# A change to a kernel

A Trainium2 kernel in raw Bass. Each change is traced through the code before it is run; then its result is given, and at the end why.

## The inputs

From the reference program:

~~~python
D_MODEL = 1024
BATCH = 1
SEQ = 256
DEPTH = 2
N_MIXERS = 2
N_MOBA = (DEPTH + 1) // 2
N_GDN = DEPTH // 2
MOBA_HEAD_DIM = 128
MOBA_HEADS = D_MODEL // MOBA_HEAD_DIM
MOBA_WIDTH = MOBA_HEADS * MOBA_HEAD_DIM
MOBA_BLOCK = 256
MOBA_TOP_K = 3
MOBA_Q_CHUNK = 64
MOBA_IN = 4 * MOBA_WIDTH
GDN_HEAD_DIM = 128
GDN_HEADS = D_MODEL // GDN_HEAD_DIM
GDN_WIDTH = GDN_HEADS * GDN_HEAD_DIM
GDN_CONV = 4
GDN_CHUNK = 64
GDN_IN = 4 * GDN_WIDTH + 2 * GDN_HEADS
DEEPNORM_ALPHA = (2.0 * DEPTH) ** 0.25
DEEPNORM_BETA = (8.0 * DEPTH) ** -0.25
LN_EPS = 1e-5
RMS_EPS = 1e-6
L2_EPS = 1e-6
ADA_INIT_SCALE = 0.1
NEG = -1e30
DEPTH_2 = 1
F32 = jnp.float32
EPS = 1e-6
MEM_LEN = 256
GRID_W = 64
CONV_W = 3
ML_HEADS = 4
ML_HEAD_DIM = 128
ML_WIDTH = ML_HEADS * ML_HEAD_DIM
ML_CHUNK = 64
NA_HEADS = 8
NA_HEAD_DIM = 64
NA_WIDTH = NA_HEADS * NA_HEAD_DIM
NA_WIN_ROWS_MAX = 8
NA_WIN_COLS = 16
XA_HEADS = 4
XA_HEAD_DIM = 128
XA_WIDTH = XA_HEADS * XA_HEAD_DIM
N_BRANCHES = 3
D_FF = 2816
def setup_inputs(seed=0):
    out = dict(first_inputs(seed))
    for name, value in second_inputs(seed + 1).items():
        if name != "x":
            out[name + "_2"] = value
    return out
def setup_inputs(seed=0):
    import zlib
    import numpy as np
    out = dict(_drawn_inputs(seed))
    spreads = {}
    factors = {'ln_g': 3.083,
     'gdn_norm_w': 25.836,
     'b_ml_igate_2': 64.0,
     'b_ml_conv_2': 21.582,
     'ml_norm_g_2': 19.131,
     'na_rpb_2': 28.637,
     'mem_norm_g_2': 8.0,
     'b_merge_gate_2': 8.0,
     'b_ffn_conv_2': 20.674,
     'ln_b': 4.091,
     'ffn_norm_g_2': 5.72}
    for name, (base, spread) in spreads.items():
        noise = np.random.default_rng([zlib.crc32(name.encode()), seed]).standard_normal(out[name].shape)
        drawn = base * np.exp(spread * noise) if base else spread * noise
        out[name] = __import__('jax').numpy.asarray(drawn.astype(out[name].dtype))
    for name, factor in factors.items():
        out[name] = (out[name] * factor).astype(out[name].dtype)
    return out
~~~

## The kernel

This version passes the check below. Parts that the changes do not touch are left out, as marked.

~~~python
from contextlib import ExitStack
import numpy as np
import concourse.bass as bass
from concourse import mybir
F32 = mybir.dt.float32
F32R = mybir.dt.float32r
ALU = mybir.AluOpType
ACT = mybir.ActivationFunctionType
X = mybir.AxisListType.X
P = 128
D = 1024
KT = D // P
S = 256
NEG = -1e30
DEPTH = 2
ALPHA = (2.0 * DEPTH) ** 0.25
LN_EPS = 1e-5
EPS = 1e-6
FF = 2816
FT = FF // P
UNIT = 8
GROUP = 4
PAIR = 2
RAW = 4
ADA = 48
LEVELS = 7
STAGES = [("moba_in", 32), ("moba_out", 8), ("gdn_in", 32), ("gdn_out", 8),
          ("mem_kv", 8), ("w_in", 32), ("merge", 24), ("branch", 12), ("w_out", 8), ("ffn_up", 44),
          ("ffn_down", FT)]
FIRST = {}
_n = 0
for _name, _count in STAGES:
    FIRST[_name] = _n
    _n += _count
# ... lines 35 to 43 stand in the diff
COUNT = dict(STAGES)
# ... lines 45 to 52 stand in the diff
          ("merge_b", 24), ("ffn_norm", 8), ("ffn_conv", 66), ("ffn_conv_b", 22),
          ("a_log", 1), ("dt_bias", 1), ("b_ig", 1), ("b_fg", 1)]
PCOL = {}
# ... lines 56 to 62 left out
CCOL = {}
# ... lines 64 to 68 left out
ML_ROWS = 36
def build(nc, io):
    ctx = ExitStack()
    with ctx:
        _program(nc, io, ctx)
def _program(nc, io, ctx):
# ... lines 75 to 81 stand in the diff
        ("_centred", "_scaled", "_x"): [("ln0", KT), ("ln1", KT)],
# ... lines 83 to 90 left out
    for kinds, order in turns.items():
        for kind in kinds:
            at = 0
# ... lines 94 to 97 left out
    def sem(name):
        name = shared.get(name, name)
        if name not in sems:
            sems[name] = ctx.enter_context(nc.semaphore(name))
        return sems[name]
    def after(name, n):
        return sem(name), n + start.get(name, 0)
# ... lines 105 to 107 left out
    in_hi = sb("in_hi", [P, FT, S], F32R)
    in_lo = sb("in_lo", [P, FT, S], F32R)
    x_t = sb("x_t", [P, KT, S])
    proj = sb("proj", [P, 32, S])
# ... lines 112 to 115 left out
    cs = sb("cs", [P, KT])
    mod = sb("mod", [P, 2, 24])
    stat = sb("stat", [P, 2, S])
    ln_bias = sb("ln_bias", [P, 2, KT])
    rows = sb("rows", [ML_ROWS, 6, S])
# ... lines 121 to 123 left out
    small = sb("small", [P, 2, 16])
    work = sb("work", [P, 5 * 1024])
    memkv = sb("memkv", [P, 8, S])
    mem_vnat = sb("mem_vnat", [P, 2, 4 * P])
    ps = ctx.enter_context(nc.psum_tensor("ps", [P, 8, 512], F32))
    def area(at, *shape, of=work):
        v = of[:, at:at + int(np.prod(shape))]
# ... lines 131 to 141 stand in the diff
    fbuf = [area(2048 + 512 * u, 2, S) for u in range(2)]
    eb = [area(2048, 4, S), area(1024, 4, S)]
    ml_vnat = area(0, 2, 4 * P)
    wsum = area(3584, 2, S)
# ... lines 146 to 160 left out
    y_nat = proj[:, 0:KT, :].rearrange("p (t a) b -> p t (a b)", t=2)
# ... lines 162 to 165 left out
    ones = consts[:, CCOL["fw"]:CCOL["fw"] + P]
# ... lines 167 to 169 left out
    def param(name, k=0, n=1, rows_=P):
        return params[0:rows_, PCOL[name] + k:PCOL[name] + k + n]
# ... lines 172 to 174 left out
    def half(bank, k):
        return ps[:, bank, k * S:(k + 1) * S]
    def flat(t):
        return t.rearrange("p a b -> p (a b)")
    loaded, hi_done, lo_done, unit_done, taken = (sem(n) for n in
        ("pair_loaded", "unit_hi", "unit_lo", "unit_multiplied", "bank_taken"))
    def all_taken(name, n=None):
        return GROUP + FIRST[name] + (COUNT[name] if n is None else n)
    block = ctx.enter_context(nc.Block())
    @block.sync
    def _(sp):
        sp.dma_start(params[:], io["params"]).then_inc(sem("params_in"), 16)
        def load(g, src, i=None):
            at = 0 if i is None else i
            if i is not None or g >= RAW:
                sp.wait_ge(lo_done, at * RAW * PAIR + PAIR * (g - RAW + 1))
            sp.dma_start(raw[:, g % RAW, :], src).then_inc(sem(f"slot_in{g % RAW}"), 16)
            if i is not None or g >= 2:
                sp.wait_ge(sem(f"slot_in{(g - 2) % RAW}"), at * 16 + 16 * ((g - 2) // RAW + 1))
                sp.sem_inc(loaded, 1)
# ... lines 195 to 203 left out
        for g in range(2):
            load(g, io["moba_first"][g])
        load(2, io["ada_first"][0])
        sp.dma_start(x_t[:], io["x_t"]).then_inc(sem("x_in"), 16)
        for g in range(3, 10):
# ... lines 209 to 215 stand in the diff
            if start == 0:
                sp.dma_start(consts[:], io["consts"]).then_inc(sem("consts_in"), 16)
# ... lines 218 to 234 stand in the diff
            load_stage(name, head, (pairs - head) // RAW * RAW)
            done = head + (pairs - head) // RAW * RAW
            load_stage(name, done, pairs - done)
        for g in (137, 138):
            sp.wait_ge(sem(f"slot_in{g % RAW}"), 16 * (g // RAW + 1))
            sp.sem_inc(loaded, 1)
# ... lines 241 to 246 left out
    def _(pe):
# ... lines 248 to 300 left out
        def keep_warm(n, bank):
            for _ in range(n):
                pe.matmul(half(bank, 0), ident, consts[:, 0:S], start=True, stop=True)
        def sum_tiles(out, src, ready, name, tiles=KT):
            for k in range(tiles):
                pe.wait_ge(*after(ready, k + 1))
                mm = pe.matmul(out, ones, src[:, k, :], start=(k == 0), stop=(k == tiles - 1))
            mm.then_inc(sem(name), 1)
        def transposes(src, tiles, banks, name, per_bank=2):
# ... lines 310 to 359 left out
        def add_partitions(chunks, name):
            for c in chunks:
                for n in range(KT):
                    mm = pe.matmul(ps[:, 7, c * KT + n:c * KT + n + 1], acc[:, c, n * P:(n + 1) * P], ones[:, 0:1],
                                   start=True, stop=True)
            mm.then_inc(sem(name), 1)
# ... lines 366 to 396 left out
        for p in range(KT):
            ada_products(p)
            if p == 1:
                pe.wait_ge(lo_done, 3)
# ... lines 401 to 404 left out
        pe.wait_ge(lo_done, 4)
        unit(3)
# ... lines 407 to 414 stand in the diff
            for c in range(2):
                mm = pe.transpose(ps[:, bank, c * P:(c + 1) * P], proj[:, 24 + t, c * P:(c + 1) * P], ident)
# ... lines 417 to 432 left out
        high_tile("in1", 7, base=8)
# ... lines 434 to 449 stand in the diff
            mm = pe.matmul(ps[0:40, 6, 0:S], gdn_wg[:, k, :], h_t[:, k, :], start=(k == 0), stop=(k == KT - 1))
        mm.then_inc(sem("gdn_gates"), 1)
        project("gdn_in", None, first_group=1, groups=5)
# ... lines 453 to 471 left out
        for n in range(8):
            u = n % GROUP
            pe.wait_ge(lo_done, LOADED["gdn_in"] + 24 + n + 1)
            pe.wait_ge(taken, FIRST["gdn_in"] + 24 + n + 1)
# ... lines 476 to 483 stand in the diff
        pe.wait_ge(*after("gdn_silu", 6))
        pe.wait_ge(taken, all_taken("gdn_in"))
        for sg in range(2):
# ... lines 487 to 575 left out
            for q, c, p, j, t0, t1 in each():
# ... lines 577 to 580 left out
                if q % 2:
# ... lines 582 to 594 stand in the diff
        first_units("w_in", "in5")
        for k in range(KT):
            mm = pe.matmul(ps[0:64 + ML_ROWS, 6, 0:S], ml_wg[:, k, :], h_t[:, k, :], start=(k == 0), stop=(k == KT - 1))
        mm.then_inc(sem("ml_gates"), 1)
        project("w_in", None, first_group=1, groups=3)
        pe.wait_ge(taken, all_taken("w_in", 16))
# ... lines 601 to 650 left out
        pe.wait_ge(taken, all_taken("w_in", 28))
        transposes(proj[:, 24:28, :], 4, (4, 5), "na_v")
        pe.wait_ge(*after("ml_hsq", 4))
        for h in range(4):
# ... lines 655 to 661 stand in the diff
        attention("na", 8, lambda h: proj[64 * (h % 2):64 * (h % 2) + 64, 16 + h // 2, :],
# ... lines 663 to 665 left out
        pe.wait_ge(taken, all_taken("w_in"))
# ... lines 667 to 682 left out
        def seed(n):
            pe.wait_ge(taken, all_taken("w_out", n + 1))
            for t in range(2):
                pe.matmul(ps[:, 4 + 2 * t + n // 4, (n % 4) * P:(n % 4 + 1) * P], x_t[:, n, t * P:(t + 1) * P], ident,
# ... lines 687 to 696 stand in the diff
        def down(k, t):
# ... lines 698 to 718 left out
    def _(act):
        act_in = [0]
        def link(ins):
            act_in[0] += 1
            ins.then_inc(sem("act_chain"), 1)
            act.wait_ge(*after("act_chain", act_in[0]))
# ... lines 725 to 734 left out
        def high(name, n):
            if FIRST[name] + n >= GROUP:
                act.wait_ge(unit_done, FIRST[name] + n - GROUP + 1)
            high_part(place(name, n), n % GROUP)
# ... lines 739 to 746 left out
        def plain(dst):
            def evac(i, u):
                act.copy(dst[:, bass.ds(i * GROUP + u, 1), :], ps[:, u:u + 1, 0:S]).then_inc(taken, 1)
            return evac
        def split(tag, tiles, src, ready, ready_at, base=0):
            for k in range(tiles):
# ... lines 753 to 770 stand in the diff
        act.wait_ge(*after("params_in", 16))
        act.activation(cs[:], param("c", 0, 8), ACT.Silu).then_inc(sem("cs_ready"), 1)
        act.wait_ge(*after("cs_ready", 1))
        for n in range(GROUP):
            high("moba_in", n)
        for k in range(KT):
            act.wait_ge(sem("ada_rows"), k + 1)
            if k >= 2:
# ... lines 779 to 785 stand in the diff
            act.copy(dst, half(n % GROUP, 0)).then_inc(taken, 1)
# ... lines 787 to 795 left out
        def attention(name, heads, finish, beside=None, round_next=None):
            for h in range(heads + 1):
                if h < heads:
                    act.wait_ge(*after(f"{name}_max", h + 1))
                    for qt in range(2):
                        act.activation(lg[name][h % 2][:, qt, :], lg[name][h % 2][:, qt, :], ACT.Exp,
                                       bias=small[:, 0, 4 * (h % 2) + qt:4 * (h % 2) + qt + 1],
# ... lines 803 to 840 left out
        def moba_finish(h):
            act.wait_ge(*after("moba_out", h + 1))
            act.copy(in_hi[:, 8 + h, :], gated[h % 2]).then_inc(sem("in1_hi"), 1)
# ... lines 844 to 846 left out
        for n in range(KT):
            high("moba_out", n + GROUP)
        squares("ln0", x_t, "ln0_centred")
        root("ln0", LN_EPS)
# ... lines 851 to 857 stand in the diff
                act.copy(in_hi[:, k - 1, :], h_t[:, k - 1, :]).then_inc(sem("in2_hi"), 1)
        def evac_conv(i, u):
            act.wait_ge(*after("conv_free", i * GROUP + (u + 1)))
            act.copy(cin[u][:, 3:3 + S], ps[:, u, 0:S])
            act.activation(proj[:, bass.ds(i * GROUP + u, 1), :], ps[:, u:u + 1, 0:S], ACT.Copy,
                           scale=params[:, bass.ds(i * GROUP + (PCOL["gdn_conv"] + 72 + u), 1)]).then_inc(taken, 1)
        act.wait_ge(*after("ln0_x", KT))
        project("gdn_in", evac_conv, groups=1)
        act.activation(gexp[0:8, 2, 0:1], param("a_log", 0, 1, 8), ACT.Exp).then_inc(sem("gdn_a"), 1)
        act.wait_ge(*after("gdn_gates", 1))
        act.activation(rows[0:8, 3, :], ps[32:40, 6, 0:S], ACT.Sigmoid).then_inc(sem("gdn_rows"), 1)
        act.wait_ge(*after("gdn_z", 1))
        link(act.activation(rows[0:8, 1, :], rows[0:8, 0, :], ACT.Abs))
        link(act.activation(rows[0:8, 1, :], rows[0:8, 1, :], ACT.Exp, scale=-1.0))
        act.activation(rows[0:8, 1, :], rows[0:8, 1, :], ACT.Ln, bias=1.0).then_inc(sem("gdn_ln"), 1)
        project("gdn_in", evac_conv, first_group=1, groups=5)
# ... lines 874 to 888 stand in the diff
        act.copy(gcol[:].rearrange("p a b c -> p (a b c)"), ps[:, 6, 0:32]).then_inc(sem("gdn_col_done"), 1)
        act.wait_ge(*after("gdn_col_done", 1))
        act.activation(gexp[:, 1, :], gcol[:, 0, 1, :], ACT.Exp).then_inc(sem("gdn_e1"), 1)
        for sg in range(2):
# ... lines 893 to 929 left out
            for q in range(2):
# ... lines 931 to 938 stand in the diff
        for n in range(KT):
            high("gdn_out", n + GROUP)
            if n == 3:
                root("mem", EPS)
            if n in (4, 5):
                for k in range(4 * (n - 4), 4 * (n - 3)):
                    act.wait_ge(*after("mem_h", k + 1))
                    act.copy(in_hi[:, 8 + k, :], h_t[:, k, :]).then_inc(sem("in4_hi"), 1)
# ... lines 947 to 991 left out
        for h in range(4):
# ... lines 993 to 999 left out
            act.copy(flat(pt["ml"]), ps[:, 7, :]).then_inc(sem("ml_pt"), 1)
            if h < 3:
                stream("w_in", 22 + 3 * h, proj[:, 22 + 3 * h, :])
            act.wait_ge(*after("ml_pv", h + 1))
# ... lines 1004 to 1011 stand in the diff
            act.wait_ge(*after(f"{name}_pv", h + 1))
            p0 = rows_ * (h % 2) if rows_ == 64 else 0
            t = h // 2 if rows_ == 64 else h
            act.copy(in_hi[p0:p0 + rows_, base + t, :], ps[p0:p0 + rows_, 7, 0:S]).then_inc(sem(f"{name}_high"), 1)
        def gate(n):
            act.wait_ge(unit_done, FIRST["merge"] + n + 1)
            act.activation(proj[:, n, :], half(n % GROUP, 0), ACT.Identity, bias=param("merge_b", n)).then_inc(taken, 1)
# ... lines 1019 to 1025 left out
        act.wait_ge(taken, all_taken("merge"))
        for b in range(3):
            act.activation(proj[:, 8 * b:8 * b + 8, :], proj[:, 8 * b:8 * b + 8, :], ACT.Sigmoid).then_inc(sem("gates"), 1)
        act.wait_ge(taken, all_taken("merge"))
        for n in range(COUNT["branch"]):
            high("branch", n + GROUP)
        split("in7", KT, lambda k: h_t[:, k, :], "merged", lambda k: 9 + k // 2)
        root_table()
        for n in range(KT):
            high("w_out", n + GROUP)
            act.wait_ge(taken, all_taken("w_out", n + 1))
            square("ffn", x_t, n)
        root("ffn", EPS, (3, 1))
        split("in8", KT, lambda k: h_t[:, k, :], "ffn_h", lambda k: k + 1)
        def ffn(i, base):
            first = FIRST["ffn_up"] + GROUP * base
            for m in range(2):
                act.wait_ge(unit_done, i * GROUP + (first + 2 * m + 1))
                act.wait_ge(*after("ffn_pair_free", i * 2 + (2 * base + m + 1)))
                act.copy(cin[m][:, 1:1 + S], ps[:, 2 * m, 0:S]).then_inc(taken, 1)
                act.wait_ge(unit_done, i * GROUP + (first + 2 * m + 2))
                act.copy(fbuf[m][:, 1, :], ps[:, 2 * m + 1, 0:S]).then_inc(taken, 1)
# ... lines 1048 to 1054 left out
                act.activation(fbuf[m][:, 0, :], fbuf[m][:, 0, :], ACT.Gelu_apprx_tanh,
                               bias=params[:, bass.ds(i * 2 + (PCOL["ffn_conv_b"] + 2 * base + m), 1)]
# ... lines 1057 to 1069 left out
        for t in range(2):
            act.wait_ge(sem("down_done"), t + 1)
            for c in range(2):
                if c:
                    act.wait_ge(sem("final_gained"), 2 * t + 1)
# ... lines 1075 to 1085 stand in the diff
        count = [0]
        def link(ins):
            count[0] += 1
            ins.then_inc(sem("dve_chain"), 1)
            dve.wait_ge(*after("dve_chain", count[0]))
        def unit_at(r, i=None, stride=0):
            c = slice((r % PAIR) * UNIT * P, (r % PAIR + 1) * UNIT * P)
            if i is None:
                return raw[:, (r // PAIR) % RAW, c]
            slot = (i * (stride // PAIR) + r // PAIR) % RAW
            return raw[:, bass.ds(slot, 1), c].rearrange("p a b -> p (a b)")
        def low_part(src, u):
            dve.tensor_tensor(w_lo[:, u, :], src, w_hi[:, u, :].bitcast(F32), ALU.subtract).then_inc(lo_done, 1)
        def low(name, n):
            dve.wait_ge(hi_done, FIRST[name] + n + 1)
            low_part(unit_at(place(name, n)), n % GROUP)
# ... lines 1102 to 1104 left out
        def project(name, before=None, first_group=0, groups=None):
# ... lines 1106 to 1111 left out
        def split(tag, tiles, src, base=0):
# ... lines 1113 to 1116 left out
        def h_tile(k):
            return h_t[:, k, :]
# ... lines 1119 to 1132 left out
        def modulation(at, chunks, column, one_plus=None):
            link(dve.tensor_tensor(flat_mod[:, KT * at:KT * (at + chunks)], ps[:, 7, column:column + KT * chunks],
                                   param("ada_b", KT * at, KT * chunks), ALU.add))
            if one_plus is not None:
                scale = flat_mod[:, one_plus * KT:one_plus * KT + KT]
                link(dve.tensor_scalar(scale, scale, 1.0, None, ALU.add))
        pair_of = lambda v: v.rearrange("p (a b) -> p a b", a=2)
        for k in range(KT):
            dve.wait_ge(sem("ada_columns"), k + 1)
            dve.tensor_tensor(pair_of(mod[:, 0, 0:2 * KT])[:, :, k:k + 1], pair_of(ps[:, 6 + k % 2, 0:2]),
                              pair_of(param("ada_b", 0, 2 * KT))[:, :, k:k + 1], ALU.add).then_inc(sem("mod_tile"), 1)
            dve.wait_ge(sem("mod_tile"), k + 1)
# ... lines 1145 to 1156 stand in the diff
                r = MIXED + 2 * u + 1
                dve.wait_ge(loaded, i * (8 // PAIR) + (r // PAIR + 1))
                dve.wait_ge(lo_done, i * 8 + r)
# ... lines 1160 to 1171 stand in the diff
                    dve.wait_ge(*after(f"{name}_scores", h + 1))
# ... lines 1173 to 1180 left out
                if h < heads:
# ... lines 1182 to 1184 left out
                    for qt in range(2):
                        ins = dve.tensor_scalar(lg[name][h % 2][:, qt, :], lg[name][h % 2][:, qt, :], a[:, qt:qt + 1], None, ALU.mult)
# ... lines 1187 to 1197 left out
        def moba_logits(h):
            for qt in range(2):
                ins = dve.scalar_tensor_tensor(lg["moba"][h % 2][:, qt, :], half(4 + h % 2, qt), float(P) ** -0.5,
                                               strip("neg", qt), ALU.mult, ALU.add)
            ins.then_inc(sem("moba_logits"), 1)
        def moba_finish(h):
# ... lines 1204 to 1206 left out
            dve.tensor_tensor(gated[h % 2], half(7, 0), proj[:, 16 + h, :], ALU.mult).then_inc(sem("moba_out"), 1)
            dve.wait_ge(*after("in1_hi", h + 1))
            dve.tensor_tensor(in_lo[:, 8 + h, :], gated[h % 2], in_hi[:, 8 + h, :].bitcast(F32), ALU.subtract
                              ).then_inc(sem("in1_lo"), 1)
# ... lines 1211 to 1227 stand in the diff
            y = half(n % GROUP, 0)
            dve.wait_ge(unit_done, FIRST[name] + (n if unit is None else unit) + 1)
            if gate is None:
                dve.tensor_tensor(x_t[:, n, :], x_t[:, n, :], y, ALU.add).then_inc(taken, 1)
            else:
                dve.scalar_tensor_tensor(x_t[:, n, :], y, gate, x_t[:, n, :], ALU.mult, ALU.add).then_inc(taken, 1)
        def centre(tag):
            dve.wait_ge(*after(f"{tag}_sum", 1))
            for k in range(KT):
                dve.scalar_tensor_tensor(x_t[:, k, :], half(4, 0), -1.0 / D, x_t[:, k, :], ALU.mult, ALU.add
# ... lines 1238 to 1244 stand in the diff
        def low_input(tag, k, src, base=0):
# ... lines 1246 to 1270 stand in the diff
            dve.memset(cin[m][:, 0:3], 0.0).then_inc(sem("edges"), 1)
        def conv(i, u):
            first = FIRST["gdn_in"]
            dve.wait_ge(taken, i * GROUP + (GROUP + first + u + 1))
            tile = proj[:, bass.ds(i * GROUP + u, 1), :]
            for n, tap in enumerate((2, 1, 0)):
                if n:
                    dve.wait_ge(*after("conv_tap", i * 8 + (2 * u + n)))
                ins = dve.scalar_tensor_tensor(tile, cin[u][:, tap:tap + S].rearrange("p (a b) -> p a b", a=1),
# ... lines 1280 to 1291 left out
        for c in range(2):
            ins = dve.tensor_tensor_scan(rows[0:8, 2, c * P:(c + 1) * P], rows[0:8, 4, c * P:(c + 1) * P],
                                         rows[0:8, 0, c * P:(c + 1) * P], 0.0, ALU.add, ALU.add)
        ins.then_inc(sem("gdn_rows"), 1)
        project("gdn_in", conv, first_group=1, groups=5)
        def unit_length(t):
            two = proj[:, 2 * t:2 * t + 2, :]
            dve.wait_ge(*after("gdn_unit_bc", t + 1))
# ... lines 1300 to 1316 stand in the diff
        dve.tensor_tensor(gexp[:, 1, :], gexp[:, 1, :], gcol[:, 1, 1, :], ALU.mult).then_inc(sem("gdn_e1"), 1)
        dve.wait_ge(*after("gdn_unit", 8))
        one = ident.rearrange("p (a b) -> p a b", a=1).to_broadcast([P, 4, P])
        for sg in range(2):
            for p in range(2):
# ... lines 1322 to 1327 left out
                for m in range(2):
# ... lines 1329 to 1332 left out
                    for c in range(2):
                        ins = dve.tensor_scalar(dec[:, 2 * m + c, :], ps[:, m, c * P:(c + 1) * P],
# ... lines 1335 to 1346 left out
            for lv in range(LEVELS):
                for p in range(2):
                    n = (sg * LEVELS + lv) * 2 + p
                    t, tt = tri(8, 2 * sg + p), tri(16, 2 * sg + p)
                    if lv == 0:
                        dve.wait_ge(*after("gdn_p", n + 1))
                        dve.tensor_tensor(t, one, ps[:, 6 + p, :].rearrange("p (a b) -> p a b", a=4), ALU.subtract)
                        dve.tensor_tensor(tt, one, ctm[p], ALU.subtract).then_inc(sem("gdn_t"), 1)
# ... lines 1355 to 1359 left out
                    dve.tensor_tensor(tt, tt, ps[:, 2 * p + 1, :].rearrange("p (a b) -> p a b", a=4), ALU.subtract
                                      ).then_inc(sem("gdn_t"), 1)
            dve.wait_ge(*after("gdn_s1", sg + 1))
# ... lines 1363 to 1368 stand in the diff
                dve.wait_ge(*after("gdn_osq", t + 1))
                src = two
            else:
                dve.wait_ge(*after("gdn_osq", t + 1))
# ... lines 1373 to 1380 stand in the diff
                two = proj[:, 2 * t:2 * t + 2, :]
# ... lines 1382 to 1461 left out
        for h in range(4):
# ... lines 1463 to 1473 left out
            for d in range(2):
                r = h + 32 * d
                ins = dve.tensor_tensor(den[:, 2 * d:2 * d + 2].rearrange("p (a b) -> p a b", b=1),
# ... lines 1477 to 1482 left out
            for qt in range(2):
                ins = dve.tensor_scalar(wsum[:, qt, :], e[:, qt, :], den[:, qt:qt + 1], None, ALU.mult)
            link(ins)
            for qt in range(2):
                dve.scalar_tensor_tensor(wsum[:, qt, :], e[:, 2 + qt, :], den[:, 2 + qt:3 + qt], wsum[:, qt, :],
                                         ALU.mult, ALU.add).then_inc(sem("ml_w"), 1)
            for n in range(3 if h < 3 else 2):
                low("w_in", 20 + 3 * h + n + GROUP)
            dve.wait_ge(*after("ml_o", 1))
# ... lines 1492 to 1499 stand in the diff
            dve.wait_ge(*after("ml_rms_bc", t + 1))
# ... lines 1501 to 1504 left out
        def na_logits(h):
            dve.wait_ge(*after("na_bias", h + 1))
            dve.scalar_tensor_tensor(flat(lg["na"][h % 2]), ps[:, 4 + h % 2, :], 64.0 ** -0.5, flat(bias[h % 2]),
                                     ALU.mult, ALU.add).then_inc(sem("na_logits"), 1)
# ... lines 1509 to 1584 left out
        for t in range(2):
# ... lines 1586 to 1589 left out
            dve.tensor_tensor(y_nat[:, t, 0:512], ps[:, 4 + 2 * t, :], gain[:, 0:512], ALU.mult
                              ).then_inc(sem("final_gained"), 1)
# ... lines 1592 to 1612 stand in the diff
                else:
                    pool.wait_ge(*after(f"{tag}_total", k - 1))
                    ins = pool.tensor_tensor(stat[:, 0, :], stat[:, 0, :], src[:, k, :], ALU.add)
                ins.then_inc(sem(f"{tag}_total"), 1)
# ... lines 1617 to 1619 left out
        for sg in range(2):
            for p in range(2):
                g = 2 * sg + p
                for m in range(2):
                    pool.wait_ge(*after("gdn_qe", 2 * g + m + 1))
                    ins = pool.tensor_tensor(qg[:, 2 * p + m, :], qg[:, 2 * p + m, :], proj[:, 2 * g + m, P:S], ALU.mult)
# ... lines 1626 to 1680 left out
    return np.ascontiguousarray(np.hstack([out[n] for n, _ in CONSTS]).astype(np.float32))
# ... lines 1682 to 1687 left out
def _paired(units):
    return np.ascontiguousarray(units.reshape(-1, PAIR, P, UNIT * P).transpose(0, 2, 1, 3).reshape(-1, P, PAIR * UNIT * P))
# ... lines 1690 to 1701 left out
def kernel(**inputs):
# ... lines 1703 to 1709 left out
    moba_in = _rows_of(_by_output(np.concatenate([moba[:, :2048], moba[:, 3072:], moba[:, 2048:3072]], 1)))
# ... lines 1711 to 1720 stand in the diff
    a["mem_kv"] = _pairs(_by_output(t["w_mem_kv_2"][0]))
    a["w_in"] = _pairs(_by_output(np.concatenate([w_in[:, :2048], w_in[:, 2064:4112]], 1)))
# ... lines 1723 to 1731 left out
    a["x_t"] = _tiles(t["x"][0])
# ... lines 1733 to 1759 left out
    io = {n: nc.dram_tensor(f"in_{n}", v.shape, F32, kind="ExternalInput").ap() for n, v in a.items()}
# ... lines 1761 to 1765 left out
~~~

## The check

Each version is built for the chip and then run in the instruction-level simulator with its race detector on. The run must end, and the outputs must be finite and agree with the reference within bounds. A version can fail by a data race, a semaphore race, a deadlock, NaN or inf, wrong values, a read of memory that it has not written, or a refusal by the build. The simulator fills memory that was never written with NaN and refuses most reads of bytes that still belong to an earlier tile. The race detector takes semaphore waits and drains, with what follows from them, as order. Queue order serves between TensorE's matmuls and transposes, except in the row-tile case below; on another engine it does not order a compute instruction's write after an earlier compute instruction's read, whatever the distance. It also counts as data races, when nothing orders them, two engines on one PSUM bank and 32-partition quadrant, reads included; two matmuls from different row tiles of one tiling mode into one bank and quadrant; and two Pool instructions in which different Q7 cores both read or both write the same 16 partitions, the cores being counted from each operand's start partition. A wait on an engine's compute instruction covers its earlier compute instructions. Most reads of SBUF or PSUM bytes last written under another tensor's name are refused, padding included.

## Change 1, to the kernel above

~~~diff
--- before.py
+++ after.py
@@ -35,9 +35,9 @@
 UNITS = _n
 ADA_FIRST = GROUP
 MIXED = ADA_FIRST + 16
-OUT_FIRST = MIXED + 2 * (32 - GROUP)
-ADA_LAST = OUT_FIRST + GROUP
-LOADED = {n: 16 + f + 32 for n, f in FIRST.items()}
+PLAIN = MIXED + 2 * 24
+ADA_LATE = PLAIN + GROUP + 40
+LOADED = {n: f + (40 if n in ("moba_out", "gdn_in") else 48) for n, f in FIRST.items()}
 LOADED["moba_in"] = MIXED - 2 * GROUP
 STRIDE = {n: 8 if n == "moba_in" else 4 for n in FIRST}
 STEP = {n: 2 if n == "moba_in" else 1 for n in FIRST}
@@ -45,8 +45,8 @@
 def place(name, n):
     if name == "moba_in" and n < GROUP:
         return n
-    if name == "moba_out" and n < GROUP:
-        return OUT_FIRST + n
+    if name == "moba_in" and n >= 28:
+        return PLAIN + n - 28
     return LOADED[name] + STRIDE[name] * (n // GROUP) + STEP[name] * (n % GROUP)
 PARAMS = [("c", 8), ("ada_b", 48), ("ln_g", 16), ("ln_b", 16), ("gdn_conv", 96), ("gdn_norm", 1),
           ("ml_conv", 24), ("ml_conv_b", 8), ("ml_norm", 4), ("mix_norm", 8), ("mem_norm", 8),
@@ -75,7 +75,7 @@
     def sb(name, shape, dt=F32):
         return ctx.enter_context(nc.sbuf_tensor(name, shape, dt))
     turns = {
-        ("_total",): [(n, KT - 1) for n in ("ln0", "ln1", "ffn")],
+        ("_total",): [(n, KT - 2) for n in ("ln0", "ln1", "ffn")],
         ("_sum",): [("ln0", 1), ("ln1", 1)],
         ("_root", "_sumsq"): [("ln0", 1), ("mem", 1), ("ln1", 1), ("mix", 1), ("ffn", 1)],
         ("_sq",): [(n, KT) for n in ("ln0", "mem", "ln1", "mix", "ffn")],
@@ -131,11 +131,14 @@
         return v.rearrange("p (a b) -> p a b", a=shape[0]) if len(shape) == 2 else v
     acc = area(0, 4, D)
     sq = area(0, KT, S)
+    first_h = proj[:, 24:32, :]
+    sq_of = {"ln0": proj[:, 24:32, :], "mem": sq, "ln1": sq, "mix": sq, "ffn": sq}
     h_t = area(2048, KT, S)
     vnat = area(0, 2, D)
     lg = {n: [area(2048, 2, S), area(2560, 2, S)] for n in ("na", "xa")}
     pt = {n: area(3072, 2, S) for n in ("ml", "na", "xa")}
     bias = [area(4096, 2, S), area(4608, 2, S)]
+    acc_late = area(0, D, of=memkv[:].rearrange("p a b -> p (a b)"))
     ada_rows = [area(4096 + S * n, S) for n in range(2)]
     cs_wide = area(4608, KT, 32)
     cin = [area((S + 3) * u, S + 3) for u in range(GROUP)]
@@ -209,7 +212,7 @@
             load(g, io["ada_first"][g - 2])
         load(10, io["mixed"][0])
         load(11, io["mixed"][1])
-        for start, stop in ((0, 3), (3, 6)):
+        for start, stop in ((0, 3), (3, 5)):
             with sp.Fori(start, stop) as i:
                 for c in range(RAW):
                     load(12 + c, io["mixed"][bass.ds(i * RAW + (2 + c), 1)].rearrange("a p n -> (a p) n"), i)
@@ -218,17 +221,16 @@
                 sp.dma_start(gdn_wg[:], io["gdn_wg"]).then_inc(sem("gate_w_in"), 16)
                 sp.dma_start(ml_wg[:], io["ml_wg"]).then_inc(sem("gate_w_in"), 16)
         for c in range(2):
-            load(36 + c, io["mixed"][26 + c])
+            load(32 + c, io["mixed"][22 + c])
         for c in range(2):
-            load(38 + c, io["moba_out"][c])
-        for c in range(2):
-            load(40 + c, io["ada_last"][c])
-        for c in range(2):
-            load(42 + c, io["moba_out"][2 + c])
-        for name, units in STAGES[2:]:
+            load(34 + c, io["moba_last"][c])
+        for name, units in STAGES[1:]:
             if name == "ffn_up":
                 sp.wait_ge(*after("na_logits", 8))
                 sp.dma_start(gain, io["final_gain"]).then_inc(sem("gain_in"), 16)
+            if name == "gdn_out":
+                for c in range(4):
+                    load(ADA_LATE // PAIR + c, io["ada_late"][c])
             pairs = units // PAIR
             head = -(LOADED[name] // PAIR) % RAW if pairs > 2 * RAW else 0
             load_stage(name, 0, head)
@@ -407,8 +409,8 @@
         project("moba_in", None, first_group=1, groups=5)
         stream("moba_in", 24)
         pe.wait_ge(*after("consts_in", 16))
-        pe.wait_ge(lo_done, MIXED + 32)
-        add_partitions(range(0, 2), "mod_gate")
+        pe.wait_ge(lo_done, MIXED + 16)
+        add_partitions(range(0, 1), "mod_gate")
         pe.wait_ge(*after("mod_read", 1))
         def turn_v(t, bank):
             pe.wait_ge(taken, all_taken("moba_in", 25 + t))
@@ -434,16 +436,17 @@
         low_tiles("in1", base=8)
         pe.wait_ge(*after("moba_out", 8))
         project_short("moba_out", None, base=8, first=4)
-        def sum_total(bank, tag, name):
-            pe.wait_ge(*after(f"{tag}_total", KT - 1))
-            pe.matmul(half(bank, 0), ones, stat[:, 0, :], start=True, stop=True).then_inc(sem(name), 1)
+        def sum_total(out, tag, last, ready, name):
+            pe.wait_ge(*after(f"{tag}_total", KT - 2))
+            pe.matmul(out, ones, stat[:, 0, :], start=True, stop=False)
+            pe.wait_ge(*ready)
+            pe.matmul(out, ones, last, start=False, stop=True).then_inc(sem(name), 1)
         def sum_squares(tag):
-            sum_tiles(half(5, 0), sq, f"{tag}_sq", f"{tag}_sumsq")
-        sum_total(4, "ln0", "ln0_sum")
-        pe.wait_ge(lo_done, ADA_LAST + GROUP)
-        add_partitions(range(2, 4), "mod_rest")
+            sum_tiles(half(5, 0), sq_of[tag], f"{tag}_sq", f"{tag}_sumsq")
+        sum_total(half(4, 0), "ln0", x_t[:, KT - 1, :], (taken, all_taken("moba_out")), "ln0_sum")
+        add_partitions(range(1, 2), "mod_rest")
         sum_squares("ln0")
-        keep_warm(8, 6)
+        add_partitions(range(2, 3), "mod_rest")
         first_units("gdn_in", "in2")
         pe.wait_ge(*after("gate_w_in", 32))
         for k in range(KT):
@@ -476,8 +479,12 @@
             unit(u)
             if 2 <= n <= 5:
                 length_sums(n - 2)
-        keep_warm(10, 4)
-        pe.wait_ge(*after("gdn_len", 2))
+        pe.wait_ge(lo_done, ADA_LATE + KT)
+        for n in range(KT):
+            mm = pe.matmul(ps[:, 5, n:n + 1], acc_late[:, n * P:(n + 1) * P], ones[:, 0:1], start=True, stop=True)
+        mm.then_inc(sem("mod_last"), 1)
+        pe.wait_ge(*after("mod_read", 2))
+        pe.wait_ge(*after("gdn_len", 1))
         pe.wait_ge(taken, all_taken("gdn_in"))
         spread(rows[0:16, 5, :], range(16), 16, (4, 5, 7, 3), "gdn_unit")
         pe.wait_ge(*after("gdn_unit", 8))
@@ -582,13 +589,13 @@
                     mm.then_inc(sem("gdn_ot"), 1)
         out_sums(1)
         keep_warm(5, 1)
-        pe.wait_ge(*after("gdn_rms", 2))
+        pe.wait_ge(*after("gdn_rms", 1))
         spread(rows[0:8, 5, :], range(8), 8, (4, 5, 6, 7), "gdn_gated")
         first_units("gdn_out", "in3")
         sum_squares("mem")
         project_short("gdn_out", None, first=4)
         keep_warm(3, 6)
-        sum_total(4, "ln1", "ln1_sum")
+        sum_total(half(4, 0), "ln1", x_t[:, KT - 1, :], (taken, all_taken("gdn_out")), "ln1_sum")
         project_short("mem_kv", "in4", base=8, between={1: lambda: sum_squares("ln1"), 4: lambda: sum_squares("mix")})
         pe.wait_ge(taken, all_taken("mem_kv"))
         transposes(memkv[:, 4:8, :], 4, (4, 5), "mem_v")
@@ -655,7 +662,8 @@
             mm = pe.matmul(ps[0:4, 6, 0:S], pick(h, 4), gsq[:, h, :], start=(h == 0), stop=(h == 3))
         mm.then_inc(sem("ml_hsum"), 1)
         stream("w_in", 31)
-        pe.wait_ge(*after("ml_root", 2))
+        pe.wait_ge(*after("ml_root", 1))
+        pe.wait_ge(*after("ml_h", 4))
         pe.wait_ge(*after("na_v_natural", 2))
         spread(rows[0:4, 0, :], range(4), 4, (6, 7), "ml_rms")
         pe.wait_ge(*after("ml_rms", 2))
@@ -687,10 +695,9 @@
                           start=(n % 4 == 0), stop=False)
         for n in range(KT - 1):
             seed(n)
-        pe.wait_ge(*after("ffn_total", KT - 1))
-        pe.matmul(half(3, 1), ones, stat[:, 0, :], start=True, stop=True).then_inc(sem("ffn_sumsq"), 1)
+        sum_total(half(3, 1), "ffn", sq[:, KT - 1, :], after("ffn_sq", KT), "ffn_sumsq")
         seed(KT - 1)
-        keep_warm(7, 2)
+        keep_warm(3, 2)
         first_units("ffn_up", "in8")
         project("ffn_up", None, first_group=1, groups=10)
         first = FIRST["ffn_down"]
@@ -753,18 +760,20 @@
                 act.wait_ge(*after(ready, ready_at(k)))
                 act.copy(in_hi[:, base + k, :], src(k)).then_inc(sem(f"{tag}_hi"), 1)
         def square(tag, src, k):
-            act.activation(sq[:, k, :], src[:, k, :], ACT.Square).then_inc(sem(f"{tag}_sq"), 1)
+            act.activation(sq_of[tag][:, k, :], src[:, k, :], ACT.Square).then_inc(sem(f"{tag}_sq"), 1)
         def squares(tag, src, ready=None):
             for k in range(KT):
                 if ready:
                     act.wait_ge(*after(ready, k + 1))
                 square(tag, src, k)
         def root_table():
-            link(act.activation(small[:, 1, 13:14], eps_col(EPS), ACT.Sqrt))
+            link(act.activation(small[:, 1, 13:14], eps_col(EPS), ACT.Ln))
+        def inverse_root(out, total, eps, mean, done):
+            link(act.activation(out, total, ACT.Ln, bias=eps, scale=mean))
+            act.activation(out, out, ACT.Exp, scale=-0.5).then_inc(sem(done), 1)
         def root(tag, eps, at=(5, 0)):
             act.wait_ge(*after(f"{tag}_sumsq", 1))
-            act.activation(stat[:, 1, :], half(*at), ACT.Sqrt, bias=eps_col(eps), scale=1.0 / D
-                           ).then_inc(sem(f"{tag}_root"), 1)
+            inverse_root(stat[:, 1, :], half(*at), eps_col(eps), 1.0 / D, f"{tag}_root")
         def eps_col(eps):
             return small[:, 1, 15:16] if eps == LN_EPS else small[:, 1, 14:15]
         act.sem_inc(taken, GROUP)
@@ -779,7 +788,8 @@
                 act.wait_ge(sem("ada_columns"), k - 1)
             act.copy(ada_rows[k % 2], half(4 + k % 2, 0)).then_inc(sem("ada_copied"), 1)
             act.wait_ge(*after("h0", k + 1))
-            act.copy(in_hi[:, k, :], h_t[:, k, :]).then_inc(sem("in0_hi"), 1)
+            act.copy(in_hi[:, k, :], first_h[:, k, :]).then_inc(sem("in0_hi"), 1)
+            act.activation(x_t[:, k, :], x_t[:, k, :], ACT.Copy, scale=ALPHA).then_inc(sem("x_alpha"), 1)
         project("moba_in", plain(proj), groups=6)
         def copy_out(name, n, dst):
             act.wait_ge(unit_done, FIRST[name] + n + 1)
@@ -851,7 +861,7 @@
         for k in range(KT + 1):
             if k < KT:
                 act.wait_ge(*after("ln0_scaled", k + 1))
-                act.activation(h_t[:, k, :], sq[:, k, :], ACT.Identity, bias=ln_bias[:, 0, k:k + 1],
+                act.activation(h_t[:, k, :], sq_of["ln0"][:, k, :], ACT.Identity, bias=ln_bias[:, 0, k:k + 1],
                                scale=mod[:, 1, 8 + k:9 + k]).then_inc(sem("h1"), 1)
             if k >= 1:
                 act.wait_ge(*after("h1", k))
@@ -874,15 +884,17 @@
         for n in range(8):
             act.wait_ge(unit_done, FIRST["gdn_in"] + 24 + n + 1)
             act.copy(proj[:, 24 + n, :], half(n % GROUP, 0)).then_inc(taken, 1)
-            high("gdn_in", 24 + n + GROUP)
+            if n < GROUP:
+                high("gdn_in", 28 + n)
+            else:
+                high("gdn_out", n - GROUP)
             if n < 6:
                 act.wait_ge(*after("conv_free", GROUP + 4 * (n + 1)))
                 act.activation(proj[:, 4 * n:4 * n + 4, :], proj[:, 4 * n:4 * n + 4, :], ACT.Silu
                                ).then_inc(sem("gdn_silu"), 1)
             if n == 6:
                 act.wait_ge(*after("gdn_sum", 4))
-                act.activation(rows[0:16, 5, :], ps[0:16, 7, 0:S], ACT.Sqrt, bias=small[0:16, 1, 14:15]
-                               ).then_inc(sem("gdn_len"), 1)
+                inverse_root(rows[0:16, 5, :], ps[0:16, 7, 0:S], small[0:16, 1, 14:15], 1.0, "gdn_len")
         act.wait_ge(taken, all_taken("gdn_in"))
         act.activation(proj[:, 24:32, :], proj[:, 24:32, :], ACT.Silu).then_inc(sem("gdn_silu"), 1)
         act.wait_ge(*after("gdn_cols", 1))
@@ -931,8 +943,7 @@
                 act.wait_ge(*after("gdn_ot", 2 * sg + q + 1))
                 act.copy(flat(proj[:, 4 * sg + 2 * q:4 * sg + 2 * q + 2, :]), ps[:, 2 + q, :]).then_inc(sem("gdn_o"), 1)
         act.wait_ge(*after("gdn_osum", 2))
-        act.activation(rows[0:8, 5, :], ps[0:8, 0, 0:S], ACT.Sqrt, bias=small[0:8, 1, 14:15], scale=1.0 / P
-                       ).then_inc(sem("gdn_rms"), 1)
+        inverse_root(rows[0:8, 5, :], ps[0:8, 0, 0:S], small[0:8, 1, 14:15], 1.0 / P, "gdn_rms")
         split("in3", KT, lambda k: proj[:, k, :], "gdn_gated", lambda k: k // 2 + 1)
         act.wait_ge(*after("mem_in", 16))
         squares("mem", proj[:, 8:16, :])
@@ -1004,8 +1015,7 @@
             act.activation(gsq[:, h, :], half(7, 0), ACT.Square).then_inc(sem("ml_hsq"), 1)
         natural("na_v", 4, (4, 5), vnat)
         act.wait_ge(*after("ml_hsum", 1))
-        act.activation(rows[0:4, 0, :], ps[0:4, 6, 0:S], ACT.Sqrt, bias=small[0:4, 1, 14:15], scale=1.0 / P
-                       ).then_inc(sem("ml_root"), 1)
+        inverse_root(rows[0:4, 0, :], ps[0:4, 6, 0:S], small[0:4, 1, 14:15], 1.0 / P, "ml_root")
         stream("w_in", 31, proj[:, 31, :])
         split("in6m", 4, lambda k: proj[:, k, :], "ml_rms", lambda k: k // 2 + 1, base=8)
         def high_of(name, base, h, rows_):
@@ -1075,11 +1085,11 @@
                 act.activation(dump[:, c * 512:(c + 1) * 512], ps[:, 4 + 2 * t + c, :], ACT.Square,
                                accum_out=small[:, 0, 4 * t + c:4 * t + c + 1]).then_inc(sem("final_sq"), 1)
             act.wait_ge(sem("final_sum"), t + 1)
-            act.activation(small[:, 0, 4 * t + 2:4 * t + 3], small[:, 0, 4 * t + 2:4 * t + 3], ACT.Sqrt,
-                           bias=eps_col(EPS), scale=1.0 / D).then_inc(sem("final_root"), 1)
+            inverse_root(small[:, 0, 4 * t + 2:4 * t + 3], small[:, 0, 4 * t + 2:4 * t + 3], eps_col(EPS), 1.0 / D,
+                         "final_scale")
             act.wait_ge(sem("final_scale"), t + 1)
             act.wait_ge(sem("final_gained"), 2 * t + 2)
-            act.activation(y_nat[:, t, 0:512], y_nat[:, t, 0:512], ACT.Copy, scale=small[:, 0, 4 * t + 3:4 * t + 4]
+            act.activation(y_nat[:, t, 0:512], y_nat[:, t, 0:512], ACT.Copy, scale=small[:, 0, 4 * t + 2:4 * t + 3]
                            ).then_inc(sem("final_left"), 1)
     @block.vector
     def _(dve):
@@ -1145,12 +1155,12 @@
             dve.sem_inc(lo_done, PAIR)
             if k == 0:
                 dve.wait_ge(*after("x_in", 16))
-            dve.tensor_scalar(h_t[:, k, :], x_t[:, k, :], mod[:, 0, 8 + k:9 + k], mod[:, 0, k:k + 1], ALU.mult, ALU.add
+            dve.tensor_scalar(first_h[:, k, :], x_t[:, k, :], mod[:, 0, 8 + k:9 + k], mod[:, 0, k:k + 1], ALU.mult, ALU.add
                               ).then_inc(sem("h0"), 1)
             dve.wait_ge(*after("in0_hi", k + 1))
-            dve.tensor_tensor(in_lo[:, k, :], h_tile(k), in_hi[:, k, :].bitcast(F32), ALU.subtract
+            dve.tensor_tensor(in_lo[:, k, :], first_h[:, k, :], in_hi[:, k, :].bitcast(F32), ALU.subtract
                               ).then_inc(sem("in0_lo"), 1)
-        dve.wait_ge(*after("acc_zero", 2))
+        dve.wait_ge(*after("acc_zero", 1))
         with dve.Fori(0, 6) as i:
             for u in range(GROUP):
                 low_in_loop("moba_in", i, u)
@@ -1160,12 +1170,6 @@
                 a = acc[:, bass.ds(i // 2, 1), :].rearrange("p a b -> p (a b)")
                 dve.scalar_tensor_tensor(a, unit_at(r, i, 8), cs[:, bass.ds((i % 2) * GROUP + u, 1)], a,
                                          ALU.mult, ALU.add).then_inc(lo_done, 1)
-        def add_modulation(n):
-            r = MIXED + 2 * n + 1 if n < 28 else ADA_LAST + n - 28
-            dve.wait_ge(loaded, r // PAIR + 1)
-            dve.wait_ge(lo_done, r)
-            dve.scalar_tensor_tensor(acc[:, n // KT, :], unit_at(r), cs[:, n % KT:n % KT + 1], acc[:, n // KT, :],
-                                     ALU.mult, ALU.add).then_inc(lo_done, 1)
         def attention(name, heads, logits, finish, beside=None):
             for h in range(heads + 1):
                 if h < heads:
@@ -1211,17 +1215,12 @@
         dve.wait_ge(*after("moba_z", 1))
         dve.wait_ge(*after("mod_gate", 1))
         modulation(2, 1, 0)
-        modulation(5, 1, KT)
         dve.sem_inc(sem("mod_read"), 1)
         def beside_moba(n):
             if n in (0, 1, 3, 5):
                 low("moba_in", {0: 28, 1: 29, 3: 30, 5: 31}[n])
-            if n in (0, 2, 4, 6):
-                add_modulation(24 + n // 2)
             if n in (7, 8, 9, 10):
                 low("moba_out", n - 7)
-            if n in (11, 12, 13, 14):
-                add_modulation(17 + n)
         dve.wait_ge(*after("consts_in", 16))
         attention("moba", 8, moba_logits, moba_finish, beside=beside_moba)
         def residual(name, n, gate=None, unit=None):
@@ -1238,7 +1237,6 @@
                                          ).then_inc(sem(f"{tag}_centred"), 1)
         def invert(tag):
             dve.wait_ge(*after(f"{tag}_root", 1))
-            link(dve.reciprocal(stat[:, 1, :], stat[:, 1, :]))
         def scaled(src, dst, gain, k, done):
             dve.scalar_tensor_tensor(dst[:, k, :], src[:, k, :], param(gain[0], gain[1] + k),
                                      stat[:, 1, :], ALU.mult, ALU.mult).then_inc(sem(done), 1)
@@ -1246,25 +1244,25 @@
             dve.wait_ge(*after(f"{tag}_hi", k + 1))
             dve.tensor_tensor(in_lo[:, base + k, :], src, in_hi[:, base + k, :].bitcast(F32), ALU.subtract
                               ).then_inc(sem(f"{tag}_lo"), 1)
-        dve.wait_ge(*after("x_alpha", 1))
+        dve.wait_ge(*after("x_alpha", KT))
         for n in range(KT):
             residual("moba_out", n, mod[:, 0, 16 + n:17 + n])
             low("moba_out", n + GROUP)
         centre("ln0")
-        dve.wait_ge(*after("mod_rest", 1))
-        modulation(3, 2, 2 * KT, one_plus=4)
+        dve.wait_ge(*after("mod_rest", 2))
+        modulation(3, 2, KT, one_plus=4)
         link(dve.tensor_tensor(ln_bias[:, 0, :], param("ln_b", 0, KT), mod[:, 1, 8:16], ALU.mult))
         link(dve.tensor_tensor(ln_bias[:, 0, :], ln_bias[:, 0, :], mod[:, 1, 0:8], ALU.add))
         link(dve.tensor_scalar(ln_bias[:, 1, :], param("ln_b", 0, KT), ALPHA, None, ALU.mult))
         invert("ln0")
         for k in range(KT + 2):
             if k < KT:
-                scaled(x_t, sq, ("ln_g", 0), k, "ln0_scaled")
+                scaled(x_t, sq_of["ln0"], ("ln_g", 0), k, "ln0_scaled")
             if k >= 2:
                 low_input("in2", k - 2, h_tile(k - 2))
         dve.wait_ge(*after("ln0_scaled", KT))
         for k in range(KT):
-            dve.tensor_scalar(x_t[:, k, :], sq[:, k, :], ALPHA, ln_bias[:, 1, k:k + 1], ALU.mult, ALU.add
+            dve.tensor_scalar(x_t[:, k, :], sq_of["ln0"][:, k, :], ALPHA, ln_bias[:, 1, k:k + 1], ALU.mult, ALU.add
                               ).then_inc(sem("ln0_x"), 1)
         dve.wait_ge(*after("ln0_x", KT))
         for m in range(GROUP):
@@ -1300,17 +1298,30 @@
             dve.scalar_tensor_tensor(two, two, float(P) ** -0.5 if t < 4 else 1.0,
                                      ps[:, (4, 5, 7, 3)[t % 4], :].rearrange("p (a b) -> p a b", a=2),
                                      ALU.mult, ALU.mult).then_inc(sem("gdn_unit"), 1)
+        def late_gate(k):
+            r = ADA_LATE + k
+            dve.wait_ge(loaded, r // PAIR + 1)
+            dve.wait_ge(lo_done, r)
+            if k == 0:
+                ins = dve.tensor_scalar(acc_late, unit_at(r), cs[:, 0:1], None, ALU.mult)
+            else:
+                ins = dve.scalar_tensor_tensor(acc_late, unit_at(r), cs[:, k:k + 1], acc_late, ALU.mult, ALU.add)
+            ins.then_inc(lo_done, 1)
         for n in range(8):
-            low("gdn_in", 24 + n + GROUP)
+            if n < GROUP:
+                low("gdn_in", 28 + n)
+            else:
+                late_gate(2 * n - 8)
+                late_gate(2 * n - 7)
             if n < 4:
                 dve.wait_ge(*after("gdn_silu", n + 1))
                 if n == 3:
                     dve.wait_ge(*after("gdn_sum", 1))
                 dve.tensor_tensor(lsq[:, 4 * n % 12:4 * n % 12 + 4, :], proj[:, 4 * n:4 * n + 4, :],
                                   proj[:, 4 * n:4 * n + 4, :], ALU.mult).then_inc(sem("gdn_sq"), 1)
-            if n == 6:
-                dve.wait_ge(*after("gdn_len", 1))
-                dve.reciprocal(rows[0:16, 5, :], rows[0:16, 5, :]).then_inc(sem("gdn_len"), 1)
+        dve.wait_ge(*after("mod_last", 1))
+        link(dve.tensor_tensor(mod[:, 1, 2 * KT:3 * KT], ps[:, 5, 0:KT], param("ada_b", 5 * KT, KT), ALU.add))
+        dve.sem_inc(sem("mod_read"), 1)
         for t in range(8):
             unit_length(t)
         dve.wait_ge(*after("gdn_e1", 1))
@@ -1363,6 +1374,8 @@
             dve.tensor_copy(flat(s1), ps[:, 5, :]).then_inc(sem("gdn_s1s"), 1)
             dve.wait_ge(*after("gdn_v1", sg + 1))
             dve.tensor_copy(flat(v1), ps[:, 4, :]).then_inc(sem("gdn_v1s"), 1)
+        for n in range(GROUP):
+            low("gdn_out", n)
         for t in range(4):
             two = proj[:, 2 * t:2 * t + 2, :]
             if t < 2:
@@ -1373,8 +1386,6 @@
                 src = ps[:, t, :].rearrange("p (a b) -> p a b", a=2)
             dve.scalar_tensor_tensor(two, src, param("gdn_norm"), proj[:, 24 + 2 * t:26 + 2 * t, :],
                                      ALU.mult, ALU.mult).then_inc(sem("gdn_weighted"), 1)
-        dve.wait_ge(*after("gdn_rms", 1))
-        dve.reciprocal(rows[0:8, 5, :], rows[0:8, 5, :]).then_inc(sem("gdn_rms"), 1)
         dve.wait_ge(*after("gdn_weighted", 4))
         for t in range(KT // 2 + 1):
             if t < KT // 2:
@@ -1492,8 +1503,6 @@
             dve.wait_ge(*after("ml_hsq", h + 1))
             dve.scalar_tensor_tensor(proj[:, h, :], half(7, 0), param("ml_norm", h), proj[:, 12 + h, :],
                                      ALU.mult, ALU.mult).then_inc(sem("ml_h"), 1)
-        dve.wait_ge(*after("ml_root", 1))
-        dve.reciprocal(rows[0:4, 0, :], rows[0:4, 0, :]).then_inc(sem("ml_root"), 1)
         dve.wait_ge(*after("ml_h", 4))
         for t in range(2):
             two = proj[:, 2 * t:2 * t + 2, :]
@@ -1592,21 +1601,15 @@
             dve.wait_ge(sem("final_sq"), 2 * t + 2)
             a = small[:, 0, 4 * t:4 * t + 4]
             dve.tensor_tensor(a[:, 2:3], a[:, 0:1], a[:, 1:2], ALU.add).then_inc(sem("final_sum"), 1)
-            dve.wait_ge(sem("final_root"), t + 1)
-            dve.reciprocal(a[:, 3:4], a[:, 2:3]).then_inc(sem("final_scale"), 1)
             dve.wait_ge(sem("final_scale"), t + 1)
             dve.wait_ge(sem("final_gained"), 2 * t + 2)
-            dve.tensor_scalar(y_nat[:, t, 512:D], y_nat[:, t, 512:D], a[:, 3:4], None, ALU.mult
+            dve.tensor_scalar(y_nat[:, t, 512:D], y_nat[:, t, 512:D], a[:, 2:3], None, ALU.mult
                               ).then_inc(sem("final_right"), 1)
     @block.gpsimd
     def _(pool):
-        pool.memset(acc[:, 0:2, :], 0.0).then_inc(sem("acc_zero"), 1)
-        pool.wait_ge(*after("in0_lo", KT))
-        pool.memset(acc[:, 2:4, :], 0.0).then_inc(sem("acc_zero"), 1)
-        pool.wait_ge(*after("h0", KT))
-        pool.tensor_scalar(x_t[:], x_t[:], ALPHA, None, ALU.mult).then_inc(sem("x_alpha"), 1)
+        pool.memset(acc[:, 0:3, :], 0.0).then_inc(sem("acc_zero"), 1)
         def total(tag, src, ready):
-            for k in range(1, KT):
+            for k in range(1, KT - 1):
                 pool.wait_ge(*ready(k))
                 if k == 1:
                     ins = pool.tensor_tensor(stat[:, 0, :], src[:, 0, :], src[:, 1, :], ALU.add)
@@ -1711,10 +1714,11 @@
     moba_out = _rows_of(_by_output(t["moba_w_out"][0]))
     ada = t["ada_w"].reshape(2, KT, P, 3, KT, P)
     a["ada_first"] = np.ascontiguousarray(ada[0, :, :, 0:2].transpose(3, 1, 0, 2, 4).reshape(KT, P, PAIR * D))
-    rest = np.concatenate([ada[b, :, :, c].reshape(KT, P, D) for b, c in ((0, 2), (1, 2), (1, 0), (1, 1))])
+    rest = np.concatenate([ada[b, :, :, c].reshape(KT, P, D) for b, c in ((0, 2), (1, 0), (1, 1), (1, 2))])
     a["moba_first"] = _paired(moba_in[:GROUP])
-    a["mixed"] = _paired(np.stack([moba_in[GROUP:], rest[:28]], 1).reshape(56, P, D))
-    a["ada_last"] = _paired(rest[28:])
+    a["mixed"] = _paired(np.stack([moba_in[GROUP:28], rest[:24]], 1).reshape(48, P, D))
+    a["moba_last"] = _paired(moba_in[28:])
+    a["ada_late"] = _paired(rest[24:])
     a["moba_out"] = _paired(moba_out)
     a["gdn_in"] = _pairs(_by_output(gdn[:, :4096]))
     a["gdn_out"] = _pairs(_by_output(t["gdn_w_out"][0]))
~~~

### Trace

1. Hunks in order.
- Constants: `MIXED` = 20, `PLAIN` = 68, `ADA_LATE` = 112; `LOADED` is offset 40 or 48.
- `place`: `moba_in` 28..31 go to 68..71.
- `_total` turns become 6 each.
- New views: `first_h` and `sq_of["ln0"]` on `proj[:, 24:32]`, `acc_late` on `memkv`.
- SP: a shorter `mixed` loop, `moba_last`, `ada_late`.
- PE: `mod_gate` has one chunk; `sum_total` has two matmuls; `mod_rest` has two increments; `mod_last` goes into bank 5; waits on `mod_read`, `gdn_len`, `gdn_rms`, `ml_root`, `ml_h`.
- ACT: `inverse_root` (Ln, Exp); `x_alpha` moves from Pool; four `high("gdn_out")` calls; `final_scale`.
- DVE: `first_h`; `add_modulation` and the reciprocals removed; `late_gate`; four `low("gdn_out")` calls moved later.
- Pool: one memset of `acc[:, 0:3]`; `total` one trip shorter.
- Host: arrays reordered.

2. Do the load numbers close? `mixed` has 24 pairs: g = 10, 11; trips i = 0..4 give g = 12..31 from `mixed[2..21]`; g = 32, 33 take `mixed[22..23]`. `moba_last` is g = 34, 35, units 68..71 = `PLAIN`. `LOADED["moba_out"]` = 32+40 = 72; `gdn_in` = 80..111; `ada_late` is g = 56..59, units 112..119; `gdn_out` = 72+48 = 120. The total stays 230+48 = 278, so the tail (137, 138) holds.

3. Does `lo_done` follow unit order? The DVE loop posts 20..67, `beside_moba` posts 68..71 and 72..75, the residual loop posts 76..79 and the first four `gdn_in` units. The last `gdn_in` lows reach 112; `late_gate(0)` waits `lo_done >= 112` and k = 7 leaves 120, which PE awaits as `ADA_LATE + KT`. The numbering is unbroken.

4. Is the `acc` content right? `acc[:, i // 2]` for i = 0..5 fills chunks 0..2 = ada (0,2), (1,0), (1,1). Chunk 0 ends at trip 1, last r = 8+27 = 35, so `lo_done >= 36` = `MIXED + 16` fits. Chunks 1, 2 land in bank 7 columns 8..23, read by `modulation(3, 2, KT)` after `mod_rest >= 2`. PE reaches them after `moba_out >= 8`, posted by DVE after the loop. `acc[:, 0:3]` is `work[0:3072]`; `lg["moba"]`, `gated` and the MoBA `pt` are defined in lines left out. The passing code keeps chunks 2, 3 live through the same attention, and chunks 1, 2 overlap that range only in chunk 2.

5. Does chunk 1 survive until its new, later read? Chunk 1 is `work[1024:2048]`. Formerly `add_partitions(range(0, 2), "mod_gate")` consumed it before `mod_read`; now it is read after `ln0_sum`. `vnat = area(0, 2, D)` is `work[0:2048]`, covering chunks 0 and 1. `turn_v` waits `mod_read`, then transposes `proj[:, 24 + t]` into PSUM for a natural-layout V. The ACT copy out of those banks is left out; the printed `natural("na_v", 4, (4, 5), vnat)` uses `vnat` for a later stage. The MoBA attention call naming its V buffer is also left out. If MoBA's V goes to `vnat`, columns 1024..2047 of `work` are overwritten.

6. What do the printed lines show about that? `vnat` has shape [2, 1024], eight heads of 128, which is MoBA's width; `na_v` transposes only four tiles. The passing order is consistent with it: `mod_gate` covered exactly chunks 0 and 1, the `vnat` range, before `turn_v`, while chunks 2 and 3 were deferred. Against this, the passing `h_t` and `lg` names sit at 2048 and `lg` lists only "na" and "xa" there, so MoBA's buffers are placed elsewhere, and its V may be as well. The `mod_read` wait is also explained by bank 7 alone. One more count: DVE still accumulates chunk 2 in trips 4, 5, and chunk 1 in trips 2, 3. PE passes `stream("moba_in", 24)` only after its low part, unit 60 in trip 5, so chunk 1 is complete before `turn_v`. An overwrite would thus be ordered after the accumulation and before the `mod_rest` read, giving finite wrong shift values and no race. The suspicion stays open on unseen lines.

7. Is `first_h` safe in `proj[:, 24:32]`? DVE writes tile k, posts `h0`; ACT copies after `h0 >= k+1`; DVE subtracts after `in0_hi`. The first overwrite is unit 24's evacuation, which follows PE units that consumed `in_lo`. Moving it off `h_t` (`work[2048:4096]`) lets the early memset of chunk 2 stand alone, and `acc_zero >= 1` matches one increment.

8. `x_alpha`: ACT scales `x_t[:, k]` after `h0 >= k+1`, the completion of DVE's read. DVE's residual waits `x_alpha >= 8`. Both sides are ordered.

9. `sq_of["ln0"]`: ACT squares after `ln0_centred`; the earlier readers are the `turn_v` transposes, upstream through attention. This move protects chunk 1 from `sq = area(0, KT, S)`, which covers `work[0:2048]`, so the overlap with `sq` is closed. DVE's `scaled` follows `ln0_root`, hence `ln0_sumsq`. ACT overwrites `proj[:, 24 + n]` after `ln0_x >= 8` and its own `h1` waits.

10. Bank 7 with two `mod_rest` groups: single-shot `start=True` matmuls clear bits only, per the Trainium skill, "PSUM — Partial Sum Buffer", so columns 8..15 keep their data. DVE reads after both. The last `moba_finish` read precedes `moba_out >= 8`. In `sum_total`, no other matmul stands between the pair, and the last tile is guarded by `taken`. For "ffn", the pair in bank 3 follows `ffn_total >= 6`, with `ffn_sq` guarding tile 7.

11. Late lows of `gdn_out`. PE's loop n = 0..7 waits `lo_done >= 105..112`, all `gdn_in` units. `high("gdn_out", 0)` waits `unit_done >= 72-4+1` = 69, `gdn_in` unit 28, and needs `loaded` for g = 60, posted after g = 62 issues, which needs `lo_done >= 118`. ACT trip n = 4 therefore stalls until `late_gate(5)`. DVE trips 4..7 wait only `loaded` and `lo_done`: `late_gate(0)` needs 57, posted after load 58, needing `lo_done >= 110`; k = 6 needs 60, load 61, `lo_done >= 116`. `high("gdn_out", 2)` needs g = 61, load 63, `lo_done >= 120`. Each is met without the deferred lows, so no cycle forms. `low("gdn_in", 31)` needs ACT trip 3 only.

12. `mod_last`: bank 5 is read by DVE, then `mod_read` becomes 2, and `spread` into bank 5 waits for it. `acc_late` is first written by `tensor_scalar`, under `memkv`'s own name, long before `mem_kv`. The last earlier user of bank 5 is the `ln0` root, finished.

13. Removed reciprocals took waits with them. `gdn_len`, `gdn_rms`, `ml_root` now count 1, matched on PE. `spread(..., (6, 7), "ml_rms")` would race DVE's `half(7, 0)` read; the added `ml_h >= 4` closes it. For `gdn_gated` into banks 4..7, DVE's `s1`/`v1` copies precede products PE already consumed; `gdn_weighted` reads banks 2, 3. For `stat[:, 1]`, the linked Ln orders the in-place Exp. `root("mem")` rewrites it long after `ln0_scaled`; `ln1`, `mix` chains are left out. `final_scale` is one per t, from ACT, after `final_sum`.

14. Weighing. No printed line shows a certain race, cycle or illegal operand. The riskiest point is the late read of chunk 1: its overlap with `sq` is closed by `sq_of["ln0"]`, but its overlap with `vnat` is closed by no printed line. The printed `vnat` shape, its range and the passing chunk order all point to MoBA's V landing there, which would corrupt the shift on every schedule. The forecast is wrong finite values, with a pass as the alternative.

Verdict before the run: it gives wrong values (chance of passing: 42 in 100).

### Result

The version failed with a data race.

~~~text
PsumBankConflict: PSUM bank conflict (core 0): PE WRITE(ps) and the earlier DVE READ(ps) both use PSUM bank 3, partitions 0-31, and nothing orders them: the earlier instruction is DVE instruction #854 and engine PE is only synchronized with DVE instructions through #852.
Prior Instruction I-9464 : DVE TensorTensor wait:S[unit_multiplied]>=164 out=[dt.float32@x_t_set+1792:[[2048, 128], [1, 256]]] in=[dt.float32@x_t_set+1792:[[2048, 128], [1, 256]], dt.float32@ps_set+1536:[[4096, 128], [1, 256]]] op=AluOpType.add  update:S[bank_taken]++1
Current Instruction I-5388 :  PE Matmult wait:S[turn_total]>=18 out=[dt.float32@ps_set+1792:[[4096, 128], [1, 256]]] in=[dt.float32@stat_set:[[512, 128], [1, 256]], dt.float32@consts_set+128:[[2463, 128], [1, 128]]] start_tensor_calc=True stop_tensor_calc=False tile_size=(128, 128) tile_position=(0, 0) 
~~~

## Trying a fix

The message pairs a PE matmul into `half(3, 1)` (ps_set+1792) with DVE's earlier read of `half(3, 0)` (ps_set+1536). The DVE line writes x_t tile 7 (+1792 = 7*256) and waits for unit 164 = FIRST["w_out"] + 8, so it is `residual("w_out", 7)`, bank 7 % 4 = 3. The PE line waits `turn_total` >= 18, three turns of `KT - 2`. Formerly the sum took tile 7 too, so its wait implied that residual. The shorter `total` stops at tile 6, and `sum_total` waits for `ffn_sq` only after its first matmul. Step 10 checked tile 7's data but not its bank. PE must have `all_taken("w_out")` before the first matmul. "ln0" and "ln1" write bank 4, outside the residual's banks 0..3, so they need nothing.

~~~diff
--- before.py
+++ after.py
@@ -696,4 +696,5 @@
         for n in range(KT - 1):
             seed(n)
+        pe.wait_ge(taken, all_taken("w_out"))
         sum_total(half(3, 1), "ffn", sq[:, KT - 1, :], after("ffn_sq", KT), "ffn_sumsq")
         seed(KT - 1)
~~~

The count 168 in `taken` includes the eighth residual, so its bank 3 read precedes both matmuls. `seed(KT - 1)` already waits for the same count, and that residual does not need the sum, so no cycle appears. The shortened Pool sum and the two matmuls stay. The remaining risk is the value question of steps 5 and 6, which a race stop leaves unanswered, and the later `final_scale` code. Passing is more likely than not. Chance of passing: 74 in 100.

The patched version passed the check.

The run confirms the added wait, and the outputs agree with the reference; the patched version was not run on a chip. The patch cures the fault. It gives up only the first matmul's overlap with the eighth residual, the pair that the message reports in bank 3. Moving `seed(KT - 1)` ahead of `sum_total` would supply the same wait. That the old wait "implied that residual" likely holds, but rests on the left-out "ffn" call of `total`.

## Why change 1 failed

The Trainium skill, "PSUM — Partial Sum Buffer", gives the rule: two engines on one bank and quadrant need an order, even at disjoint columns. On a chip an overlap would raise `PSUM_COLLISION` and can corrupt the read; whether the timing overlaps there was not run.

The trace in hindsight. Step 10 reached the place and closed it wrongly: it assumed that the output bank was free, and never asked what the removed wait `ffn_total >= KT - 1` had also ordered.

The printed code pointed to the gap: `for n in range(KT - 1): seed(n)` waits through tile 6 only, and `pe.wait_ge(*ready)` comes after the first matmul. How far `ffn_total >= 6` reaches rests on the left-out call; the message settles it, with PE synchronized with DVE only through #852 and the eighth residual at #854. Step 14 left this race out of its weighing, and its forecast named the wrong failure.

The suspicion that `vnat` overwrites `acc` chunk 1 (steps 5, 6, 14) rested on unseen lines. The patched version keeps `add_partitions(range(1, 2), "mod_rest")` unchanged and agrees with the reference in the simulator, so it does not show that fault. The counts in steps 2, 3 and 11 recount correctly.

To carry over. When a matmul into PSUM is moved ahead of a wait, or its wait count is lowered, list the last earlier access, read or write, by each other engine to the output bank in the quadrants that the matmul writes, other columns included. Then check that the waits or drains before that matmul, with what follows from them, still cover each of these accesses.
